# A change to a kernel

A Trainium2 kernel in raw Bass. Each change is traced through the code before it is run; then its result is given, and at the end why.

## The inputs

From the reference program:

~~~python
D_MODEL = 1024
BATCH = 1
SEQ = 512
DEPTH = 1
CHUNK = 64
Q_BLOCK = 2 * CHUNK
MIX_WIDTH = D_MODEL
POOL_WIDTH = MIX_WIDTH // 2
POOL_WINDOWS = (2, 4, 8, 16)
POOL_GROUP = POOL_WIDTH // len(POOL_WINDOWS)
ATTN_WIDTH = MIX_WIDTH - POOL_WIDTH
ATTN_HEADS = 8
HEAD_DIM = ATTN_WIDTH // ATTN_HEADS
IN_WIDTH = POOL_WIDTH + 3 * ATTN_WIDTH + ATTN_HEADS
PEER_HEADS = 8
PEER_KEYS = 128
PEER_EXPERTS = PEER_KEYS * PEER_KEYS
PEER_QUERY = 256
PEER_TOPK = 16
PEER_TOKEN_BLOCK = 128
EPS = 1e-6
kernel_name = "hybrid_pool_fox_peer_block"
_drawn_inputs = setup_inputs
def setup_inputs(seed: int = 0) -> dict:
    key = jax.random.key(seed)
    ks = jax.random.split(key, 16)
    f32 = jnp.float32
    nrm = lambda k, shape, s: jax.random.normal(k, shape, f32) * s
    return {
        "x": jax.random.normal(ks[0], (BATCH, SEQ, D_MODEL), f32),
        "norm1_g": 1.0 + nrm(ks[1], (DEPTH, D_MODEL), 0.02),
        "w_in": nrm(ks[2], (DEPTH, D_MODEL, IN_WIDTH), D_MODEL ** -0.5),
        "b_forget": jax.random.uniform(ks[3], (DEPTH, ATTN_HEADS), f32, 1.0, 4.0),
        "q_norm_g": 1.0 + nrm(ks[4], (DEPTH, ATTN_HEADS, HEAD_DIM), 0.02),
        "k_norm_g": 1.0 + nrm(ks[5], (DEPTH, ATTN_HEADS, HEAD_DIM), 0.02),
        "w_pool": nrm(ks[6], (DEPTH, len(POOL_WINDOWS), POOL_GROUP, POOL_GROUP), POOL_GROUP ** -0.5),
        "pool_scale": 1.0 + nrm(ks[7], (DEPTH, POOL_WIDTH), 0.02),
        "w_out": nrm(ks[8], (DEPTH, MIX_WIDTH, D_MODEL), MIX_WIDTH ** -0.5),
        "norm2_g": 1.0 + nrm(ks[9], (DEPTH, D_MODEL), 0.02),
        "w_query": nrm(ks[10], (DEPTH, D_MODEL, PEER_HEADS * PEER_QUERY), D_MODEL ** -0.5),
        "peer_sub_keys": nrm(ks[11], (DEPTH, 2, PEER_KEYS, PEER_QUERY // 2), (PEER_QUERY // 2) ** -0.5),
        "expert_u": nrm(ks[12], (DEPTH, PEER_EXPERTS, D_MODEL), D_MODEL ** -0.5),
        "expert_v": nrm(ks[13], (DEPTH, PEER_EXPERTS, D_MODEL), PEER_HEADS ** -0.5),
    }
def setup_inputs(seed=0):
    import zlib
    import numpy as np
    out = dict(_drawn_inputs(seed))
    spreads = {}
    factors = {'q_norm_g': 17.762, 'k_norm_g': 17.301, 'pool_scale': 8.341, 'norm2_g': 12.949}
    for name, (base, spread) in spreads.items():
        noise = np.random.default_rng([zlib.crc32(name.encode()), seed]).standard_normal(out[name].shape)
        drawn = base * np.exp(spread * noise) if base else spread * noise
        out[name] = __import__('jax').numpy.asarray(drawn.astype(out[name].dtype))
    for name, factor in factors.items():
        out[name] = (out[name] * factor).astype(out[name].dtype)
    return out
~~~

## The kernel

This version passes the check below. Parts that the changes do not touch are left out, as marked.

~~~python
import concourse.bass as bass
from concourse import mybir
from contextlib import ExitStack
F32 = mybir.dt.float32
F32R = mybir.dt.float32r
U32 = mybir.dt.uint32
BF16 = mybir.dt.bfloat16
ALU = mybir.AluOpType
ACT = mybir.ActivationFunctionType
AX = mybir.AxisListType
P = 128
T = 512
D = 1024
KD = D // P
TB = T // P
HEADS, DH = 8, 64
WINDOWS = (2, 4, 8, 16)
PH = 8
TOPK = 16
NKEY = 128
NCH = 128
PAD = 16
EPS = 1e-6
LOWEST = -3.0e38
VALUES = (0, 1, 2, 3)
F_W, F_LOW = 4, 32
QK_W = tuple(range(5, 13))
POOL_W, OUT_W, EARLY_W = 13, 17, 25
UP_EARLY = 4
NQ = 2 * PH
QUERY_W = EARLY_W + UP_EARLY
UP_W = QUERY_W + NQ
V_W = UP_W + NCH - UP_EARLY
END_W = V_W + NCH
RAW, SPLIT = 3, 4
FIRST = P
DT = T - FIRST
DB = DT // P
ROWS = 8
PICKS = PH * TOPK
GROUP = 4
GROUPS = DT // GROUP
HALF = 64
HALVES = DT // HALF
KEPT = 2
SENT = HALVES - KEPT
HALF_GROUPS = HALF // GROUP
QUAD = 4
QUADS = NCH // QUAD
LOADS = 3
VRAW = 7
UPS_RETR, UPS_SOFT, UPS_GATE = 64, 6, 48
UP_SOFT = UP_EARLY + UPS_RETR
UP_GATE = UP_SOFT + UPS_SOFT
UP_REST = UP_GATE + UPS_GATE
CHUNK_GROUPS = GROUPS // UPS_GATE
DOTS_ROUND = 8
DOTS_RETR = 32
DOTS_WAIT, DOTS_SOFT = 5, 11
DOTS_GATE = DOTS_RETR + DOTS_SOFT
SPLITS_ON_POOL = True
PIECES = 8
LINE = 512
LEFT_EDGE = 2176
C_ID, C_MASK, C_IOTA, C_BLOCK, C_ONES, C_CNT = 0, 128, 256, 384, 512, 640
N_CONST = 704
G1, G2, QG, KG, PS, BF = 0, 8, 16, 20, 24, 28
N_VEC = 128
def program(nc, xvT, wst, consts, w_pool, keysT, uT, u, v, out):
    g_dram = nc.dram_tensor("gates_dram", (SENT, P, NCH, HALF), F32, kind="Internal").ap()
    a_dram = nc.dram_tensor("a_dram", (NCH // 2, P, 2, DT), F32, kind="Internal").ap()
    f_dram = nc.dram_tensor("forget_dram", (HEADS, T), F32, kind="Internal").ap()
# ... lines 73 to 75 left out
    with ctx:
        def sb(name, shape, dt=F32, where=ctx, side=None):
            return where.enter_context(nc.sbuf_tensor(name, shape, dt, side=side))
        def sem(name):
            return ctx.enter_context(nc.semaphore(name))
# ... lines 81 to 96 left out
        gt = [sb(f"gt{i}", [P, SENT, QUAD * HALF], F32, late, "right") for i in (1, 2)]
        wf = [sb(f"wf{i}", [P, QUAD, DT], F32, late, "right") for i in (1, 2)]
        Wh = [sb("Wh1", [P, QUAD, DT], F32R, late, "right")]
        Wl = [sb("Wl1", [P, QUAD, DT], F32R, late, "right")]
        raw = sb("raw", [P, RAW, D])
        wh = sb("wh", [P, SPLIT, D], F32R)
# ... lines 103 to 113 left out
        pT = sb("pT", [P, 2, TB, T], where=mixers)
        fg = pT[0:HEADS, 0, :, :]
        nf = sb("nf", [P, 2, T], where=mixers)
        zc = sb("zc", [P, 2, T], where=mixers)
        sq = sb("sq", [P, 3, T], where=mixers)
        sq_high = sb("sq_high", [P, T], F32R, mixers)
        sq_low = sb("sq_low", [P, T], F32R, mixers)
        blockr = identr
        pm = sb("pm", [P, T], where=mixers)
        newt = sb("newt", [P, T], where=mixers)
        wp = sb("wp", [P, 4, P], where=mixers)
        pad = sb("pad", [P, 3, PAD + T], where=mixers)
        rcol = sb("rcol", [P, TB], where=mixers)
        rrec = sb("rrec", [P, TB, 2], where=mixers)
        mixers.close()
        ups = ExitStack()
        gbuf = sb("gbuf", [P, 2, NCH, HALF], where=ups)
        act_a = sb("act_a", [P, 2, 2, DT], where=ups)
        picked = sb("picked", [P, ROWS, D], where=ups)
        picks = sb("picks", [P, PICKS], U32, ups)
        pick_a = sb("pick_a", [P, PICKS], where=ups)
        gates = ExitStack()
        oh = sb("oh", [P, 2, 2, GROUP, P], where=gates)
        sel = sb("sel", [P, 3, TB, PH, TOPK], where=gates)
        slotT = sb("slotT", [P, 2, DT], where=gates)
        junk = sb("junk", [P, D], BF16, gates)
        gates.close()
        gt.insert(0, sb("gt0", [P, SENT, QUAD * HALF], where=ups))
        wf.insert(0, sb("wf0", [P, QUAD, DT], where=ups))
        Wh.insert(0, sb("Wh0", [P, QUAD, DT], F32R, ups))
        Wl.insert(0, sb("Wl0", [P, QUAD, DT], F32R, ups))
        ups.close()
        retr = ExitStack()
        sc = sb("sc", [P, NQ, TB, NKEY], where=retr)
        qh = sb("qh", [P, 2, T], where=retr)
        sc2 = sb("sc2", [P, 4, NKEY], where=retr)
        kv = sb("kv", [P, 8, TOPK], where=retr)
        ku = sb("ku", [P, 8, TOPK], U32, where=retr)
        kf = sb("kf", [P, 8, TOPK], where=retr)
        cand = sb("cand", [P, 4, TOPK, TOPK], where=retr)
        cand2 = sb("cand2", [P, 4, TOPK * TOPK], where=retr)
        pos = sb("pos", [P, 4, TOPK], U32, where=retr)
        ab = sb("ab", [P, 2, 4, TOPK], U32, where=retr)
        abf = sb("abf", [P, 2, 4, TOPK], where=retr)
        hit = sb("hit", [P, 2, 4, TOPK, TOPK], where=retr)
        best = sb("best", [P, TB, PH, TOPK], where=retr)
        ge = sb("ge", [P, TB, PH, TOPK], where=retr)
        gs = sb("gs", [P, TB, PH], where=retr)
        gr = sb("gr", [P, TB, PH], where=retr)
        retr.close()
        y = gbuf[:, 0, :, :].rearrange("p c t -> p (c t)")
        low = [ctx.enter_context(nc.psum_tensor(f"bank{i}", [P, T], F32)) for i in range(6)]
        wide = ctx.enter_context(nc.psum_tensor("wide", [P, 2 * T], F32))
        bank = low + [wide[:, 0:T], wide[:, T:2 * T]]
        H_BANKS = (0, 3)
        GP = 2
        SS, PV = 2, 3
        S_BANK, PT_BANK = 4, 6
        GATE_BANK, IOTA_BANK = 4, 5
# ... lines 173 to 183 left out
        raw_in = [sem(f"raw_in{i}") for i in range(RAW)]
        v_in = [sem(f"v_in{i}") for i in range(VRAW)]
        w_hi, w_lo, w_used, pool_split = sem("w_hi"), sem("w_lo"), sem("w_used"), sem("pool_split")
        blockr_ready, sq_hi, sq_lo = sem("blockr_ready"), sem("sq_hi"), sem("sq_lo")
        sq_ready, sq_used, ss_done = sem("sq_ready"), sem("sq_used"), sem("ss_done")
        var_ready, ln_ready, root_ready = sem("var_ready"), sem("ln_ready"), sem("root_ready")
        root_squared = sem("root_squared")
        h_ready, h_hi, h_lo = sem("h_ready"), sem("h_hi"), sem("h_lo")
        g_ready, g_hi, g_lo = sem("g_ready"), sem("g_hi"), sem("g_lo")
        col_prod, col_ready = sem("col_prod"), sem("col_ready")
        early_scaled, early_done = sem("early_scaled"), sem("early_done")
        zc_ready, zc_used, v_saved = sem("zc_ready"), sem("zc_used"), sem("v_saved")
        f_taken, f_abs, f_ln, f_done, f_stored = (sem("f_taken"), sem("f_abs"), sem("f_ln"), sem("f_done"),
                                                  sem("f_stored"))
        nf_in = [sem("nf_in0"), sem("nf_in1")]
        s_ready, s_masked, e_ready, p_scaled = sem("s_ready"), sem("s_masked"), sem("e_ready"), sem("p_scaled")
        pt_ready, pt_saved, pv_ready = sem("pt_ready"), sem("pt_saved"), sem("pv_ready")
        att_hi, att_lo = sem("att_hi"), sem("att_lo")
        pool_prod, pool_hi, pool_lo, x1_ready = sem("pool_prod"), sem("pool_hi"), sem("pool_lo"), sem("x1_ready")
        out_done = sem("out_done")
        sc_prod, sc_saved, identr_ready = sem("sc_prod"), sem("sc_saved"), sem("identr_ready")
        gd_ready, ge_ready, sel_ready = sem("gd_ready"), sem("ge_ready"), sem("sel_ready")
        tr_ready, tr_saved = sem("tr_ready"), sem("tr_saved")
        oh_ready, oh_used, gp_used = sem("oh_ready"), sem("oh_used"), sem("gp_used")
        gp_stored = [sem("gp_stored0"), sem("gp_stored1")]
        a_out = [sem("a_out0"), sem("a_out1")]
        picks_ready, rows_t_ready = sem("picks_ready"), sem("rows_t_ready")
        row_in = [sem(f"row_in{i}") for i in range(ROWS)]
        dots_done, pick_gelu, pick_ready = sem("dots_done"), sem("pick_gelu"), sem("pick_ready")
        first_init, first_added = sem("first_init"), sem("first_added")
        x_free = sem("x_free")
        gt_in = [sem(f"gt_in{i}") for i in range(LOADS)]
        at_in = [sem(f"at_in{i}") for i in range(LOADS)]
        wf_ready, W_hi, W_lo = sem("wf_ready"), sem("W_hi"), sem("W_lo")
        v_lo = sem("v_lo")
        y_done, act_copied, dve_copied = sem("y_done"), sem("act_copied"), sem("dve_copied")
        dve_done = sem("dve_done")
        stored = sem("stored")
        FREE_BANKS = 2
        BLOCKS = {1: (0, 1), 2: (2,), 3: (3,)}
        PIECES_OF = {1: ((0, 0), (0, 1), (1, 1)), 2: ((0, 2), (1, 2), (2, 2)), 3: ((0, 3), (1, 3), (2, 3), (3, 3))}
        def pair(c, n):
            norm_a = [(2, "ss", 2 * c + 2), (3, "norm", 2 * c + 2)] if c < 3 else [(4, "poolmix", 0), (5, "mean", 1)]
            norm_b = [(1, "ss", 2 * c + 3), (4, "norm", 2 * c + 3)] if c < 3 else [(1, "poolmix", 1), (7, "mean", 2)]
            if c == 2:
                norm_b.append((7, "mean", 0))
            last = [(1, "turn", (c - 1, 3)), (7, "pv", c - 1)] if c else []
            one = [(0, "score", (c, 1)), (2, "exp", (c, 1)), (3, "scale", (c, 1)), (6, "score", (c, 2))]
            two = [(0, "exp", (c, 2)), (0, "turn", (c, 1)), (0, "scale", (c, 2)), (3, "score", (c, 3)),
                   (5, "exp", (c, 3)), (6, "turn", (c, 2)), (7, "scale", (c, 3))]
            if c < 3:
                one.append((7, "parts", 2 * c + 3))
# ... lines 236 to 239 left out
        def sums(i):
            return [(5, "ss", i), (6, "norm", i)]
# ... lines 242 to 250 left out
        def kind(n):
            return ("f" if n == F_W else "v" if n in VALUES else "qk" if n in QK_W else "pool" if n < OUT_W
                    else "out")
        def z_of(n):
            return QK_W.index(n) if n in QK_W else n - POOL_W + len(QK_W)
        def bank_of(n):
            return n % 2
        def taken(n):
            return {"f": (f_taken, 1), "out": (x1_ready, n - OUT_W + 1)}.get(kind(n)) or (zc_ready, z_of(n) + 1)
        BEGUN, LEFT = (4, 5, 6), (0, 1, 7, 2, 3)
        SQ_QK, SQ_OUT = KD, 2 * KD
        POOL_HI = tuple(range(QK_W[4] + 3, OUT_W + 3)) if SPLITS_ON_POOL else ()
        def made_hi(n):
            return n + 1 - sum(m <= n for m in POOL_HI)
        def block_of(c, b, o):
            return 2 * TB * c + 2 * b + o
        def turned(c, r, o):
            return 6 * c + 2 * (r - 1) + o + 1
        def saved(c, r, o):
            return 8 * c + (2 * (o + 1) if r == 1 else 2 * r + o + 1)
        def a_of(j):
            return act_a[:, (j // 2) % 2, j % 2, :]
        def done_up(j):
            return j - UP_EARLY + NQ + 1
        def by_dve(n):
            return n >= V_W and (n - V_W) % QUAD == QUAD - 1
        def lows(n):
            q, c = divmod(n - V_W, QUAD)
            return n + 1 if n < V_W else q + 1 if by_dve(n) else V_W + (QUAD - 1) * q + c + 1
        def raw_of(n):
            s = (n - V_W) % VRAW
            return raw[:, n % RAW, :] if n < V_W else raw[:, (V_W + s) % RAW, :] if s < RAW else xraw[:, s - RAW, :]
        def landed(n):
            c = n - V_W
            return (raw_in[n % RAW], 16 * (n // RAW + 1)) if n < V_W else (v_in[c % VRAW], 16 * (c // VRAW + 1))
        def picks_after(n):
            retr = [j for j in range(DOTS_RETR) if n == UP_W + 16 + j * 4 // 3]
            soft = [DOTS_RETR + i for i in range(DOTS_SOFT) if n == UP_W + UP_SOFT - 5 - UP_EARLY + i]
            gates = [DOTS_GATE + i for i in range(PICKS - DOTS_GATE)
                     if n == UP_W + UP_GATE - 1 - UP_EARLY + 7 * i // 12]
            downs = [PICKS + i for i in range(PICKS) if n == (V_W + i - 2 if i >= ROWS else V_W - 2 + i // 2)]
            return retr + soft + gates + downs
        def row_in_x(k):
            return (in_x[k // 2] if k else in_row), 16
        block = ctx.enter_context(nc.Block())
        @block.sync
        def _(sp):
            def load_x(i):
                sp.dma_start(x[:, 2 * i:2 * i + 2, :], xT[:, 2 * i:2 * i + 2, :]).then_inc(in_x[i], 16)
            def load_first():
                sp.dma_start(raw[:, 0, 0:T], wst[0][:, 0:T]).then_inc(in_half, 16)
                sp.dma_start(xv[:, 0:N_VEC + T], xvT[:, 0:N_VEC + T]).then_inc(in_row, 16)
                sp.dma_start(raw[:, 0, T:], wst[0][:, T:]).then_inc(raw_in[0], 16)
                sp.dma_start(x[:, 1, :], xT[:, 1, :]).then_inc(in_x[0], 16)
                load_x(1)
            def load_quad(q):
                s, chunks = q % LOADS, slice(QUAD * q, QUAD * q + QUAD)
                if q == 0:
                    sp.wait_ge(oh_used, GROUPS)
                    sp.wait_ge(pick_ready, 1)
                    for half in range(2):
# ... lines 312 to 322 left out
            def weights(n):
                if n < EARLY_W:
                    return wst[n]
                if n < QUERY_W:
                    return uT[n - EARLY_W]
                if n < UP_W:
                    return wst[EARLY_W + n - QUERY_W]
                return uT[UP_EARLY + n - UP_W] if n < V_W else v[n - V_W]
# ... lines 331 to 412 left out
        def _(act):
            split = 0
            def hi_to(last):
                nonlocal split
                while split <= min(last, END_W - 1):
                    n, split = split, split + 1
                    if n in POOL_HI:
                        continue
                    act.wait_ge(*landed(n))
                    if n >= SPLIT:
                        act.wait_ge(w_used, n - SPLIT + 1)
                    part = slice(T, D) if n < 2 else slice(0, D)
                    act.activation(wh[:, n % SPLIT, part], raw_of(n)[:, part], ACT.Copy).then_inc(w_hi, 1)
            def square(i, src):
                if i >= 3:
                    act.wait_ge(sq_used, i - 2)
                act.activation(sq[:, i % 3, :], src, ACT.Square).then_inc(sq_ready, 1)
            def forget(h):
                act.dma_start(nf[:, h % 2, :], f_dram[h:h + 1, :].broadcast_to([P, T])).then_inc(nf_in[h % 2], 16)
            act.preload_act_table_set("natural_log_exp_and_others")
            roots = 0
            for what, i in in_turn:
                if what == "norm1":
                    act.wait_ge(in_half, 16)
                    act.activation(wh[:, 0, 0:T], raw[:, 0, 0:T], ACT.Copy).then_inc(half_hi, 1)
                    act.wait_ge(in_row, 16)
                    act.activation(vec[:, G1:G1 + 2 * KD], vec[:, G1:G1 + 2 * KD], ACT.Copy, scale=D ** 0.5)\
                       .then_inc(gains, 1)
                    act.wait_ge(gains, 1)
                    for k in range(KD):
# ... lines 443 to 445 left out
                        if k == 2:
                            act.wait_ge(*landed(1))
                            act.activation(wh[:, 1, 0:T], raw[:, 1, 0:T], ACT.Copy).then_inc(half_hi, 1)
                            hi_to(1)
                        square(k, x[:, k, :])
                        if k in (0, 3, 5):
                            hi_to((k + 1) // 2)
                elif what == "proj":
# ... lines 454 to 456 left out
                    if kind(n) == "f":
                        act.wait_ge(w_used, F_W + 1)
                        act.activation(fg[:, 2, :], bank[bank_of(n)][F_LOW:F_LOW + HEADS, :], ACT.Copy).then_inc(f_low, 1)
                        act.wait_ge(f_abs, 1)
                        act.activation(fg[:, 1, :], fg[:, 1, :], ACT.Exp).then_inc(f_ln, 1)
# ... lines 462 to 467 left out
                    elif kind(n) in ("qk", "pool"):
# ... lines 469 to 474 left out
                        if kind(n) == "qk":
                            square(SQ_QK + z, bank[bank_of(n)][:, :])
                        act.activation(zc[:, z % 2, :], bank[bank_of(n)][:, :], ACT.Copy).then_inc(zc_ready, 1)
                        if kind(n) == "qk":
                            hi_to(n + 3)
# ... lines 480 to 486 left out
                    elif kind(n) == "out":
# ... lines 488 to 490 left out
                        act.wait_ge(g_ready, KD + m + 1)
                        act.activation(mh[:, m, :], zc[:, m % 2, :], ACT.Copy).then_inc(g_hi, 1)
                elif what == "parts":
                    if i == 2:
                        act.wait_ge(in_consts, 16)
                        act.activation(blockr[:, :], block_ones, ACT.Copy).then_inc(blockr_ready, 1)
                    act.wait_ge(sq_ready, SQ_QK + i + 1)
                    act.wait_ge(sq_used, SQ_QK + i)
                    act.activation(sq_high[:, :], sq[:, (SQ_QK + i) % 3, :], ACT.Copy).then_inc(sq_hi, 1)
                elif what == "poolmix":
                    act.wait_ge(pool_prod, i + 1)
                    act.wait_ge(in_row, 16)
                    act.activation(hh[:, i, :], bank[SS][:, :], ACT.Copy, scale=vec[:, PS + i:PS + i + 1])\
                       .then_inc(pool_hi, 1)
                elif what == "exp":
                    c, r = i
                    for b in BLOCKS[r]:
                        for o in range(2):
                            act.wait_ge(s_masked, block_of(c, b, o) + 1)
                            act.activation(pr[:, o, b, 0:(b + 1) * P], pr[:, o, b, 0:(b + 1) * P], ACT.Exp,
                                           bias=rmin[:, b, o:o + 1], scale=-1.0, accum_out=rsum[:, b, o:o + 1])\
                               .then_inc(e_ready, 1)
                    if r == 3 and c < 3:
                        forget(2 * c + 2)
                        forget(2 * c + 3)
                elif what == "turn":
# ... lines 517 to 519 left out
                    for o in range(2):
                        from_ = bank[PT_BANK + o]
                        act.wait_ge(pt_ready, turned(c, r, o))
                        if r == 1:
                            act.activation(pT[:, o, 0, 0:2 * P], from_[:, 0:2 * P], ACT.Copy).then_inc(pt_saved, 1)
                            act.activation(pT[:, o, 1, P:2 * P], from_[:, 2 * P:3 * P], ACT.Copy).then_inc(pt_saved, 1)
                        else:
                            act.activation(pT[:, o, 0:r + 1, r * P:(r + 1) * P],
                                           from_[:, 0:(r + 1) * P].rearrange("p (k q) -> p k q", k=r + 1), ACT.Copy)\
                               .then_inc(pt_saved, 1)
                elif what == "pv":
                    act.wait_ge(pv_ready, i + 1)
                    act.activation(hh[:, 4 + i, :], bank[PV][:, :], ACT.Copy).then_inc(att_hi, 1)
                if what == "norm1":
                    hi_to(SPLIT)
                if what in ("norm1", "ss", "norm2"):
                    act.wait_ge(var_ready, roots + 1)
                    act.activation(root[:, :], bank[SS][:, :], ACT.Ln).then_inc(ln_ready, 1)
                    act.wait_ge(ln_ready, roots + 1)
                    act.activation(root[:, :], root[:, :], ACT.Exp, scale=-0.5).then_inc(root_ready, 1)
                    act.wait_ge(root_ready, roots + 1)
                    act.activation(newt[:, :], root[:, :], ACT.Square).then_inc(root_squared, 1)
# ... lines 542 to 544 left out
                if what == "norm2":
                    for k in range(KD):
# ... lines 547 to 549 left out
                        if k in (0, 3, 6):
                            hi_to(EARLY_W + 3 + k // 3)
                        act.activation(hh[:, k, :], bank[H_BANKS[k % 2]][:, :], ACT.Copy).then_inc(h_hi, 1)
                if what == "early":
                    for j in range(UP_EARLY):
                        act.wait_ge(early_scaled, j + 1)
                        act.activation(a_of(j), bank[S_BANK + j][:, 0:DT], ACT.Gelu).then_inc(early_done, 1)
                        hi_to(EARLY_W + j + SPLIT)
                        if j % 2:
                            act.wait_ge(early_done, j + 1)
                            act.dma_start(a_dram[j // 2], act_a[:, j // 2, :, :]).then_inc(a_out[j // 2], 16)
            act.wait_ge(in_consts, 16)
            act.activation(identr[:, :], ident, ACT.Copy).then_inc(identr_ready, 1)
            act.sem_inc(gp_used, FREE_BANKS)
            def save_scores(k):
                act.wait_ge(sc_prod, k + 1)
                act.activation(sc[:, k, :, :].rearrange("p b k -> p (b k)"), bank[S_BANK + k % 2][:, :], ACT.Copy)\
                   .then_inc(sc_saved, 1)
            for k in range(NQ):
                n = QUERY_W + k
                act.wait_ge(w_used, n + 1)
                if k >= 2:
                    act.wait_ge(sc_prod, k - 1)
                act.activation(qh[:, k % 2, :], bank[n % 2][:, :], ACT.Copy).then_inc(out_done, 1)
                hi_to(n + SPLIT)
                if k:
                    save_scores(k - 1)
            save_scores(NQ - 1)
            def up(j):
                n = UP_W + j - UP_EARLY
                if j % 2 == 0:
                    act.wait_ge(a_out[(j // 2) % 2], 16 * (j // 4))
                act.wait_ge(w_used, n + 1)
                act.activation(a_of(j), bank[n % 2][:, 0:DT], ACT.Gelu).then_inc(out_done, 1)
                hi_to(n + SPLIT)
                if j % 2:
                    act.wait_ge(out_done, done_up(j))
                    act.dma_start(a_dram[j // 2], act_a[:, (j // 2) % 2, :, :]).then_inc(a_out[(j // 2) % 2], 16)
            for j in range(UP_EARLY, UP_SOFT):
                up(j)
            act.wait_ge(gd_ready, 1)
            act.activation(ge[:, :, :, :], best[:, :, :, :], ACT.Exp).then_inc(ge_ready, 1)
            for j in range(UP_SOFT, UP_GATE - 1):
                up(j)
            for a in range(2):
                act.wait_ge(tr_ready, a + 1)
                act.activation(slotT[:, a, 0:DT], bank[S_BANK + a][:, 0:DT], ACT.Copy).then_inc(tr_saved, 1)
            act.wait_ge(tr_saved, 2)
            act.activation(bank[IOTA_BANK][:, 0:P], iota, ACT.Copy).then_inc(tr_saved, 1)
            up(UP_GATE - 1)
            for j in range(UP_GATE, UP_REST):
                for g in range(CHUNK_GROUPS * (j - UP_GATE), CHUNK_GROUPS * (j - UP_GATE + 1)):
                    half, at = g // HALF_GROUPS, GROUP * (g % HALF_GROUPS)
                    if at == 0 and half >= 2:
                        act.wait_ge(gp_stored[half % 2], 16 * PIECES * (half // 2))
                    act.wait_ge(oh_used, g + 1)
                    act.activation(gbuf[:, half % 2, :, at:at + GROUP],
                                   bank[GP + g % 2][:, :].rearrange("j (t i) -> j i t", t=GROUP), ACT.Copy)\
                       .then_inc(gp_used, 1)
                up(j)
                full, piece = divmod(CHUNK_GROUPS * (j - UP_GATE + 1) // (HALF_GROUPS // PIECES), PIECES)
                if 1 <= full <= SENT:
                    half, rows = full - 1, slice(piece * NCH // PIECES, (piece + 1) * NCH // PIECES)
                    if piece == 0:
                        act.wait_ge(gp_used, FREE_BANKS + HALF_GROUPS * full)
                    act.dma_start(g_dram[half, :, rows, :], gbuf[:, half % 2, rows, :])\
                       .then_inc(gp_stored[half % 2], 16)
            act.wait_ge(dots_done, PICKS)
            act.activation(pick_a[:, :], pick_a[:, :], ACT.Gelu).then_inc(pick_gelu, 1)
            def weights_hi(q):
                if q >= 2:
                    act.wait_ge(w_used, V_W + QUAD * (q - 1))
                act.wait_ge(wf_ready, 2 * (q + 1))
                act.activation(Wh[q % 2][:, :, :], wf[q % LOADS][:, :, :], ACT.Copy).then_inc(W_hi, 1)
            for j in range(UP_REST, NCH):
                if j == NCH - 1:
# ... lines 626 to 631 left out
            for b in range(DB):
                act.wait_ge(y_done, 2 * b + 2)
                act.activation(y[:, (1 + b) * D + T:(2 + b) * D], bank[2 * b + 1][:, :], ACT.Copy).then_inc(act_copied, 1)
        @block.tensor
        def _(pe):
            def three(dst, ah, al, bh, bl, start, stop):
                pe.matmul(dst, ah, bh, start=start, stop=False)
                pe.matmul(dst, ah, bl, start=False, stop=False)
                return pe.matmul(dst, al, bh, start=False, stop=stop)
            def project(dst, s, right_h, right_l, between=None, order=range(KD), at=slice(0, T), first=0, last=KD - 1):
                for k in order:
                    if between is not None:
                        between(k)
                    done = three(dst, wh[:, s, k * P:(k + 1) * P], wl[:, s, k * P:(k + 1) * P],
                                 right_h[:, k, at], right_l[:, k, at], k == first, k == last)
                if order[-1] == last:
                    done.then_inc(w_used, 1)
            def sum_square(i):
                if i < 2:
                    pe.wait_ge(sq_ready, SQ_QK + i + 1)
                    done = pe.matmul(bank[SS][:, :], block_ones, sq[:, (SQ_QK + i) % 3, :], start=True, stop=True)
                else:
                    pe.wait_ge(blockr_ready, 1)
                    pe.wait_ge(sq_lo, i - 1)
                    pe.matmul(bank[SS][:, :], blockr[:, :], sq_high[:, :], start=True, stop=False)
                    done = pe.matmul(bank[SS][:, :], blockr[:, :], sq_low[:, :], start=False, stop=True)
                done.then_inc(sq_used, 1)
            def sum_all(used):
                pe.wait_ge(sq_used, used)
                pe.matmul(bank[SS][:, :], ones, newt[:, :], start=True, stop=True).then_inc(ss_done, 1)
# ... lines 662 to 665 left out
            def free_bank(n):
                if bank_of(n) in last_in_bank:
                    pe.wait_ge(*taken(last_in_bank[bank_of(n)]))
                last_in_bank[bank_of(n)] = n
            def run(what, i, inner):
# ... lines 671 to 680 left out
                elif what == "proj":
# ... lines 682 to 711 left out
                    def between(k):
                        if n == OUT_W and k < 4:
                            pe.wait_ge(pool_lo, k + 1)
                        elif n == OUT_W:
                            pe.wait_ge(att_lo, k - 3)
                        for at, w, j in inner:
                            if at == k:
                                run(w, j, [])
                    begun = n in (OUT_W, OUT_W + 1)
                    if kd == "f":
                        for k in range(KD):
                            at = slice(k * P, (k + 1) * P)
                            pe.matmul(bank[bank_of(n)][:, :], wl[:, n % SPLIT, at], mh[:, k, :], start=(k == 0),
                                      stop=False)
                            last = pe.matmul(bank[bank_of(n)][:, :], wh[:, n % SPLIT, at], ml[:, k, :], start=False,
                                             stop=(k == KD - 1))
                        last.then_inc(w_used, 1)
# ... lines 729 to 749 left out
                elif what == "score":
# ... lines 751 to 757 left out
                    for b in BLOCKS[r]:
                        at = P if b == 1 else 0
                        for o in range(2):
                            rows = slice(DH * o, DH * o + DH)
                            last = pe.matmul(bank[S_BANK + o][:, at:at + (b + 1) * P], qn[rows, c, b * P:(b + 1) * P],
                                             kn[rows, c, 0:(b + 1) * P], start=True, stop=True)
                        last.then_inc(s_ready, 1)
                elif what == "turn":
                    c, r = i
                    pe.wait_ge(p_scaled, block_of(c, BLOCKS[r][-1], 1) + 1)
                    for o in range(2):
                        if r > 1:
                            pe.wait_ge(pt_saved, saved(c, r - 1, o))
                        elif c:
                            pe.wait_ge(pt_saved, saved(c - 1, 3, o))
                        for at, (key, b) in enumerate(PIECES_OF[r]):
                            last = pe.transpose(bank[PT_BANK + o][:, at * P:(at + 1) * P],
                                                pr[:, o, b, key * P:(key + 1) * P], ident)
                        last.then_inc(pt_ready, 1)
                elif what == "pv":
# ... lines 778 to 781 left out
                    for key in range(TB):
                        for o in range(2):
                            at = slice(c * P + DH * o, c * P + DH * o + DH)
                            last = pe.matmul(bank[PV][DH * o:DH * o + DH, key * P:T], vs[:, key, at],
                                             pT[:, o, key, key * P:T], start=(key == 0), stop=(key == TB - 1))
                    last.then_inc(pv_ready, 1)
                elif what == "early":
                    def first_early(k):
                        if k == KD - 3:
                            sum_all(3 * KD)
                        pe.wait_ge(g_lo, KD + k + 1)
                    for j in range(UP_EARLY):
                        pe.wait_ge(w_lo, EARLY_W + j + 1)
                        project(bank[S_BANK + j][:, 0:DT], (EARLY_W + j) % SPLIT, mh, ml,
                                first_early if j == 0 else None, at=slice(FIRST, T))
            for stage in stages:
                if stage[:2] not in [("proj", n) for n in VALUES[:3]]:
# ... lines 799 to 801 left out
            def scores(k):
                pe.wait_ge(out_done, k + 1)
                pe.wait_ge(early_done, UP_EARLY)
                if k >= 2:
                    pe.wait_ge(sc_saved, k - 1)
                for b in range(TB):
                    last = pe.matmul(bank[S_BANK + k % 2][:, b * P:(b + 1) * P], qh[:, k % 2, b * P:(b + 1) * P],
                                     keys[:, k % 2, :], start=True, stop=True)
                last.then_inc(sc_prod, 1)
            for k in range(NQ):
# ... lines 812 to 818 left out
                if k == 3:
                    pe.wait_ge(identr_ready, 1)
                    for kk in range(KD):
                        at = slice(kk * P, (kk + 1) * P)
                        pe.matmul(wide[:, at], hh[:, kk, 0:FIRST], identr[:, :], start=(kk % 4 == 0), stop=False)
                        last = pe.matmul(wide[:, at], hl[:, kk, 0:FIRST], identr[:, :], start=False,
                                         stop=(kk % 4 == 3))
                    last.then_inc(rows_t_ready, 1)
            scores(NQ - 1)
            def up(n, static, between=None):
                pe.wait_ge(w_lo, n + 1)
                pe.wait_ge(out_done, n - (QUERY_W + 1))
                project(bank[static % 2][:, 0:DT], static % SPLIT, hh, hl, between, at=slice(FIRST, T))
            def ups_of(first, count):
                static = UP_W + first - UP_EARLY
                with pe.Fori(0, count // SPLIT) as it:
                    for i in range(SPLIT):
                        up(it * SPLIT + (static + i), static + i)
                for n in range(static + count - count % SPLIT, static + count):
                    up(n, n)
            def turn(a):
                for b in range(DB):
                    last = pe.transpose(bank[S_BANK + a % 2][:, b * P:(b + 1) * P],
                                        sel[:, a, 1 + b, :, :].rearrange("p h k -> p (h k)"), ident)
                last.then_inc(tr_ready, 1)
            def turn_gates(k):
                if k == KD - 1:
                    pe.wait_ge(tr_saved, 1)
                    turn(2)
            ups_of(UP_EARLY, UPS_RETR + UPS_SOFT - 1)
            pe.wait_ge(sel_ready, 1)
            pe.wait_ge(sc_saved, NQ)
            turn(0)
            turn(1)
            last_soft = UP_W + UP_GATE - 1 - UP_EARLY
            up(last_soft, last_soft, turn_gates)
            with pe.Fori(0, UPS_GATE // SPLIT) as it:
                for i in range(SPLIT):
                    def frames(k):
                        if k % 4 != 2:
                            return
                        of = CHUNK_GROUPS * i + k // 4
                        group = it * (CHUNK_GROUPS * SPLIT) + of
                        pe.wait_ge(oh_ready, group + 1)
                        pe.wait_ge(gp_used, group + 1)
                        for t in range(GROUP):
                            last = pe.matmul(bank[GP + of % 2][:, t * P:(t + 1) * P], oh[:, of % 2, 1, t, :],
                                             oh[:, of % 2, 0, t, :], start=True, stop=True)
                        last.then_inc(oh_used, 1)
                    static = UP_W + UP_GATE - UP_EARLY + i
                    up(it * SPLIT + static, static, frames)
            ups_of(UP_REST, NCH - UP_REST)
            def residual(b, done):
                for half in range(2):
                    for kk in range(4):
                        last = pe.matmul(bank[done + half][:, kk * P:(kk + 1) * P], x[:, 4 * half + kk, b * P:(b + 1) * P],
                                         ident, start=(kk == 0), stop=(b == 0 and kk == 3), is_transpose=True)
                return last
            pe.wait_ge(gp_used, FREE_BANKS + GROUPS)
            pe.wait_ge(oh_ready, GROUPS)
            residual(2, 2)
            residual(3, 4)
            pe.wait_ge(dots_done, PICKS)
            residual(0, 6).then_inc(first_init, 1)
            pe.wait_ge(out_done, done_up(NCH - 1))
            residual(1, 0).then_inc(x_free, 1)
            def quad(q, s, last):
                pe.wait_ge(W_lo, q + 1)
                for c in range(QUAD):
                    static = V_W + QUAD * s + c
                    if c == QUAD - 1:
                        pe.wait_ge(v_lo, q + 1)
                    else:
                        pe.wait_ge(w_lo, q * (QUAD - 1) + (V_W + c + 1))
                    end = last and c == QUAD - 1
                    for b in range(DB):
                        for half in range(2):
                            at, d = slice(b * P, (b + 1) * P), slice(half * T, (half + 1) * T)
                            done = three(bank[2 * b + half][:, :], Wh[s][:, c, at], Wl[s][:, c, at],
                                         wh[:, static % SPLIT, d], wl[:, static % SPLIT, d], False, end)
                            if end:
                                done.then_inc(y_done, 1)
                    if not end:
                        done.then_inc(w_used, 1)
            with pe.Fori(0, QUADS // 2 - 1) as it:
                for s in range(2):
                    quad(it * 2 + s, s, False)
            for s in range(2):
                quad(QUADS - 2 + s, s, s == 1)
        @block.vector
        def _(dve):
            count = 0
            def lo_part(i, k, hi_done, lo_done, high, low, whole):
                dve.wait_ge(hi_done, i + 1)
                dve.tensor_tensor(low[:, k, :], whole, high[:, k, :].bitcast(F32), ALU.subtract)\
                   .then_inc(lo_done, 1)
            def step(instruction):
                nonlocal count
                count += 1
                instruction.then_inc(dve_done, 1)
            def fence():
                dve.wait_ge(dve_done, count)
# ... lines 921 to 927 left out
            def add_square(k, i):
                if k:
                    dve.wait_ge(sq_ready, i + 1)
                if k == 1:
                    dve.tensor_tensor(bank[SS][:, :], sq[:, (i - 1) % 3, :], sq[:, i % 3, :], ALU.add).then_inc(sq_used, 2)
                elif k:
                    dve.wait_ge(sq_used, i)
                    dve.tensor_tensor(newt[:, :] if k == KD - 1 else bank[SS][:, :], bank[SS][:, :], sq[:, i % 3, :],
                                      ALU.add).then_inc(sq_used, 1)
            def times_gain(i, g, high, low):
                k = i % KD
                if i % KD >= 2:
                    dve.wait_ge(g_lo, i - 1)
                dve.tensor_scalar(zc[:, k % 2, :], x[:, k, :], vec[:, g + k:g + k + 1], None, ALU.mult)\
                   .then_inc(g_ready, 1)
                add_square(k, k if i < KD else SQ_OUT + k)
                lo_part(i, k, g_hi, g_lo, high, low, zc[:, k % 2, :])
            def low_weights(n, part):
                dve.tensor_tensor(wl[:, n, part], raw[:, n, part], wh[:, n, part].bitcast(F32), ALU.subtract)\
                   .then_inc(early_lo, 1)
            for what, i in in_turn:
# ... lines 949 to 1087 left out
                elif what == "score":
# ... lines 1089 to 1096 left out
                    for o in range(2):
                        if r == 1:
                            edge = bank[S_BANK + o][:, :].rearrange("p (g n) -> p g n", g=2)[:, :, 0:P]
                            step(dve.tensor_tensor(edge, edge, mask.unsqueeze(1).broadcast_to([P, 2, P]), ALU.add))
                        else:
                            edge = bank[S_BANK + o][:, r * P:(r + 1) * P]
                            step(dve.tensor_tensor(edge, edge, mask, ALU.add))
                    fence()
                    for b in blocks:
                        at, size = P if b == 1 else 0, (b + 1) * P
                        for o in range(2):
                            dve.tensor_tensor_reduce(pr[:, o, b, 0:size], bank[S_BANK + o][:, at:at + size],
                                                     nf[:, o, 0:size], 1.0, -LOWEST, ALU.add, ALU.min,
                                                     rmin[:, b, o:o + 1]).then_inc(s_masked, 1)
                elif what == "scale":
                    c, r = i
                    first, end = BLOCKS[r][0], BLOCKS[r][-1] + 1
# ... lines 1114 to 1125 left out
            def dot(j):
                if j == 0:
                    dve.wait_ge(rows_t_ready, 1)
                dve.wait_ge(row_in[j % ROWS], 16 * (j // ROWS + 1))
                if j:
                    dve.wait_ge(dots_done, j)
                dve.scalar_tensor_tensor(junk[:, :], picked[:, j % ROWS, :], 1.0, wide[:, :], ALU.mult, ALU.mult,
                                         accum_out=pick_a[:, j:j + 1]).then_inc(dots_done, 1)
            def retrieve(b, hg, dots):
# ... lines 1135 to 1156 left out
                kf2 = kf[:, :, :].rearrange("p (h a) k -> p h a k", a=2)
                step(dve.tensor_tensor(cand[:, :, :, :], kv2[:, :, 0, :].unsqueeze(3).broadcast_to(square_),
                                       kv2[:, :, 1, :].unsqueeze(2).broadcast_to(square_), ALU.add))
                step(dve.tensor_copy(kf[:, :, :], ku[:, :, :]))
                fence()
# ... lines 1162 to 1183 left out
                for a in range(2):
                    step(dve.tensor_tensor(hit[:, a], abf[:, a].unsqueeze(3).broadcast_to(square_),
                                           iota[:, 0:TOPK].unsqueeze(1).unsqueeze(1).broadcast_to(square_),
                                           ALU.is_equal))
                fence()
                for a in range(2):
                    step(dve.tensor_tensor(hit[:, a], hit[:, a], kf2[:, :, a, :].unsqueeze(2).broadcast_to(square_),
                                           ALU.mult))
                fence()
# ... lines 1193 to 1210 left out
            narrow = [P, TB * PH, TOPK]
            flat_best, flat_e = (a[:, :, :, :].rearrange("p b h k -> p (b h) k") for a in (best, ge))
            flat_s, flat_r = (a[:, :, :].rearrange("p b h -> p (b h)") for a in (gs, gr))
            step(dve.tensor_copy(flat_s, flat_best[:, :, 0:1].rearrange("p n a -> p (n a)")))
            fence()
            dve.tensor_tensor(flat_best, flat_best, flat_s.unsqueeze(2).broadcast_to(narrow), ALU.subtract)\
               .then_inc(gd_ready, 1)
            for j in range(DOTS_RETR, DOTS_RETR + DOTS_WAIT):
                dot(j)
            dve.wait_ge(ge_ready, 1)
            step(dve.tensor_reduce(flat_s, flat_e, AX.X, ALU.add))
            fence()
            step(dve.reciprocal(flat_r, flat_s))
            fence()
            dve.tensor_tensor(sel[:, 2, :, :, :].rearrange("p b h k -> p (b h) k"), flat_e,
                              flat_r.unsqueeze(2).broadcast_to(narrow), ALU.mult).then_inc(sel_ready, 1)
            for j in range(DOTS_RETR + DOTS_WAIT, DOTS_GATE):
                dot(j)
            dve.wait_ge(tr_saved, 3)
            for g in range(GROUPS):
                s, at = g % 2, slice(GROUP * g, GROUP * g + GROUP)
                if g >= 2:
                    dve.wait_ge(oh_used, g - 1)
                both = [P, 2, GROUP, P]
                step(dve.tensor_tensor(oh[:, s], bank[IOTA_BANK][:, 0:P].unsqueeze(1).unsqueeze(1).broadcast_to(both),
                                       slotT[:, 0:2, at].unsqueeze(3).broadcast_to(both), ALU.is_equal))
                if g % 9 != 8 and g < GROUPS - 1:
                    dot(DOTS_GATE + g - g // 9)
                fence()
                if g == 0:
                    dve.wait_ge(tr_ready, 3)
                dve.tensor_tensor(oh[:, s, 0], oh[:, s, 0],
                                  bank[GATE_BANK][:, at].unsqueeze(2).broadcast_to([P, GROUP, P]), ALU.mult)\
                   .then_inc(oh_ready, 1)
            dve.wait_ge(pick_gelu, 1)
            dve.tensor_tensor(pick_a[:, :], pick_a[:, :], sel[:, 2, 0, :, :].rearrange("p h k -> p (h k)"), ALU.mult)\
               .then_inc(pick_ready, 1)
            def add_row(i):
                j = PICKS + i
                dve.wait_ge(row_in[j % ROWS], 16 * (j // ROWS + 1))
                if i:
                    dve.wait_ge(first_added, i)
                else:
                    dve.wait_ge(pick_ready, 1)
                    dve.wait_ge(first_init, 1)
                dve.scalar_tensor_tensor(wide[:, :], picked[:, j % ROWS, :], pick_a[:, i:i + 1], wide[:, :],
                                         ALU.mult, ALU.add).then_inc(first_added, 1)
            def split_lo(c):
                n = V_W + c
                dve.wait_ge(w_hi, made_hi(n))
                dve.tensor_tensor(wl[:, n % SPLIT, :], raw_of(n), wh[:, n % SPLIT, :].bitcast(F32), ALU.subtract)\
                   .then_inc(v_lo, 1)
            def product(q, halves):
                s = q % LOADS
                of = wf[s][:, :, halves[0] * HALF:halves[1] * HALF].rearrange("p c (h t) -> p c h t", t=HALF)
                if halves[0] < SENT:
                    dve.wait_ge(gt_in[s], 16 * (q // LOADS + 1))
                    dve.wait_ge(at_in[s], 16 * (q // LOADS + 1))
                    gates_of = gt[s][:, :, :].rearrange("p h (c t) -> p c h t", c=QUAD)
                else:
                    gates_of = gbuf[:, :, QUAD * q:QUAD * q + QUAD, :].rearrange("p h c t -> p c h t")
                dve.tensor_tensor(of, gates_of, of, ALU.mult).then_inc(wf_ready, 1)
            def weights_lo(q):
                dve.wait_ge(wf_ready, 2 * (q + 1))
                dve.wait_ge(W_hi, q + 1)
                dve.tensor_tensor(Wl[q % 2][:, :, :], wf[q % LOADS][:, :, :], Wh[q % 2][:, :, :].bitcast(F32),
                                  ALU.subtract).then_inc(W_lo, 1)
            dve.wait_ge(gp_used, FREE_BANKS + GROUPS)
            for halves in ((0, SENT), (SENT, HALVES)):
                product(0, halves)
# ... lines 1281 to 1301 left out
_OUT = "out_dram"
def _constants(np):
    c = np.zeros((P, N_CONST), np.float32)
    p = np.arange(P)
    c[:, C_ID:C_ID + P] = np.eye(P)
    c[:, C_MASK:C_MASK + P] = np.where(p[None, :] <= p[:, None], 0.0, 1.0e30)
    c[:, C_IOTA:C_IOTA + P] = p[None, :]
    c[:, C_BLOCK:C_BLOCK + P] = p[:, None] // DH == p[None, :] // DH
    c[:, C_ONES:C_ONES + P] = 1.0
    for g, w in enumerate(WINDOWS):
        c[:, C_CNT + PAD * g:C_CNT + PAD * (g + 1)] = 1.0 / np.minimum(np.arange(PAD) + 1, w)
    return c
def kernel(x, norm1_g, w_in, b_forget, q_norm_g, k_norm_g, w_pool, pool_scale, w_out,
# ... lines 1315 to 1321 left out
    def column_chunks(w):
        n = w.shape[1] // P
        return w.reshape(KD, P, n, P).transpose(2, 1, 0, 3).reshape(n, P, KD * P)
# ... lines 1325 to 1348 left out
    aps = [nc.dram_tensor(n, v.shape, mybir.dt.from_np(v.dtype), kind="ExternalInput").ap() for n, v in ins.items()]
    aps.append(nc.dram_tensor(_OUT, (TB, P, D), F32, kind="ExternalOutput").ap())
# ... lines 1351 to 1354 left out
~~~

## The check

Each version is built for the chip and then run in the instruction-level simulator with its race detector on. The run must end, and the outputs must be finite and agree with the reference within bounds. A version can fail by a data race, a semaphore race, a deadlock, NaN or inf, wrong values, a read of memory that it has not written, or a refusal by the build. The simulator fills memory that was never written with NaN and refuses most reads of bytes that still belong to an earlier tile.

## Change 1, to the kernel above

~~~diff
--- before.py
+++ after.py
@@ -135,7 +135,7 @@
         gates = ExitStack()
         oh = sb("oh", [P, 2, 2, GROUP, P], where=gates)
         sel = sb("sel", [P, 3, TB, PH, TOPK], where=gates)
-        slotT = sb("slotT", [P, 2, DT], where=gates)
+        slotT = sb("slotT", [P, 3, DT], where=gates)
         junk = sb("junk", [P, D], BF16, gates)
         gates.close()
         gt.insert(0, sb("gt0", [P, SENT, QUAD * HALF], where=ups))
@@ -205,6 +205,7 @@
         gd_ready, ge_ready, sel_ready = sem("gd_ready"), sem("ge_ready"), sem("sel_ready")
         tr_ready, tr_saved = sem("tr_ready"), sem("tr_saved")
         oh_ready, oh_used, gp_used = sem("oh_ready"), sem("oh_used"), sem("gp_used")
+        oh_equal, oh_scaled = sem("oh_equal"), sem("oh_scaled")
         gp_stored = [sem("gp_stored0"), sem("gp_stored1")]
         a_out = [sem("a_out0"), sem("a_out1")]
         picks_ready, rows_t_ready = sem("picks_ready"), sem("rows_t_ready")
@@ -597,7 +598,15 @@
             act.wait_ge(tr_saved, 2)
             act.activation(bank[IOTA_BANK][:, 0:P], iota, ACT.Copy).then_inc(tr_saved, 1)
             up(UP_GATE - 1)
+            act.wait_ge(tr_ready, 3)
+            act.activation(slotT[:, 2, 0:DT], bank[GATE_BANK][:, 0:DT], ACT.Copy).then_inc(tr_saved, 1)
+            act.wait_ge(tr_saved, 4)
             for j in range(UP_GATE, UP_REST):
+                odd = CHUNK_GROUPS * (j - UP_GATE) + 1
+                act.wait_ge(oh_equal, odd // 2 + 1)
+                for t in range(GROUP):
+                    act.activation(oh[:, odd % 2, 0, t, :], oh[:, odd % 2, 0, t, :], ACT.Copy,
+                                   scale=slotT[:, 2, GROUP * odd + t:GROUP * odd + t + 1]).then_inc(oh_scaled, 1)
                 for g in range(CHUNK_GROUPS * (j - UP_GATE), CHUNK_GROUPS * (j - UP_GATE + 1)):
                     half, at = g // HALF_GROUPS, GROUP * (g % HALF_GROUPS)
                     if at == 0 and half >= 2:
@@ -859,7 +868,10 @@
                             return
                         of = CHUNK_GROUPS * i + k // 4
                         group = it * (CHUNK_GROUPS * SPLIT) + of
-                        pe.wait_ge(oh_ready, group + 1)
+                        if of % 2:
+                            pe.wait_ge(oh_scaled, it * (GROUP * SPLIT) + GROUP * (i + 1))
+                        else:
+                            pe.wait_ge(oh_ready, it * SPLIT + (i + 1))
                         pe.wait_ge(gp_used, group + 1)
                         for t in range(GROUP):
                             last = pe.matmul(bank[GP + of % 2][:, t * P:(t + 1) * P], oh[:, of % 2, 1, t, :],
@@ -875,7 +887,8 @@
                                          ident, start=(kk == 0), stop=(b == 0 and kk == 3), is_transpose=True)
                 return last
             pe.wait_ge(gp_used, FREE_BANKS + GROUPS)
-            pe.wait_ge(oh_ready, GROUPS)
+            pe.wait_ge(oh_ready, GROUPS // 2)
+            pe.wait_ge(oh_scaled, GROUP * (GROUPS // 2))
             residual(2, 2)
             residual(3, 4)
             pe.wait_ge(dots_done, PICKS)
@@ -1232,10 +1245,16 @@
                 if g >= 2:
                     dve.wait_ge(oh_used, g - 1)
                 both = [P, 2, GROUP, P]
-                step(dve.tensor_tensor(oh[:, s], bank[IOTA_BANK][:, 0:P].unsqueeze(1).unsqueeze(1).broadcast_to(both),
-                                       slotT[:, 0:2, at].unsqueeze(3).broadcast_to(both), ALU.is_equal))
+                equal = dve.tensor_tensor(oh[:, s], bank[IOTA_BANK][:, 0:P].unsqueeze(1).unsqueeze(1).broadcast_to(both),
+                                          slotT[:, 0:2, at].unsqueeze(3).broadcast_to(both), ALU.is_equal)
+                if g % 2:
+                    equal.then_inc(oh_equal, 1)
+                else:
+                    step(equal)
                 if g % 9 != 8 and g < GROUPS - 1:
                     dot(DOTS_GATE + g - g // 9)
+                if g % 2:
+                    continue
                 fence()
                 if g == 0:
                     dve.wait_ge(tr_ready, 3)
~~~

### Trace

1. The hunks, in order.
- `slotT` grows to `[P, 3, DT]`; `junk` moves up behind it.
- New semaphores `oh_equal`, `oh_scaled`.
- ScalarE copies `bank[GATE_BANK]` (bank 4) into `slotT[:, 2]`, then waits `tr_saved >= 4`.
- ScalarE, per `j`, waits on `oh_equal` and scales `oh[:, 1, 0, t, :]` in place, four times, each adding 1 to `oh_scaled`.
- TensorE `frames` waits on `oh_scaled` for odd `of`, on a halved `oh_ready` for even.
- TensorE before `residual` waits `oh_ready >= 48` and `oh_scaled >= 192`.
- VectorE: odd `g` increments `oh_equal` and skips the fence and the multiply.

2. Constants. DT = 384, GROUPS = 96, UPS_GATE = 48, CHUNK_GROUPS = 2, SPLIT = 4, UP_SOFT = 68, UP_GATE = 74, UP_REST = 122. With jj = j - 74 from 0 to 47, `odd` = 2jj + 1 runs 1 to 95, and `odd % 2` is always 1.

3. Space and aliasing. The growth is 384 × 4 = 1536 bytes. A total cannot be formed, since some allocations are left out. `gates.close()` precedes `gt0`, `wf0`, `Wh0`, `Wl0`, so these overlay the gate tensors. The gate group was 8192 + 6144 + 3072 + 2048 = 19456 bytes and becomes 20992. The overlay is 4096 + 3 × 6144 = 22528 bytes, so the peak of `ups` does not rise.

Does the shift hit `retr`? `retr` opens after `ups.close()` and starts where `gbuf` starts. Its size is 32768 + 4096 + 2048 + 1536 + 4096 + 4096 + 256 + 1024 + 8192 + 4096 + 256 = 62464 bytes, inside `gbuf`'s 65536. The gate tensors lie beyond it.

Relative to the start of `oh`, `slotT[:, 2]` is bytes 17408 to 18944 and `junk` is now 18944 to 20992. `Wl0` spans 16384 to 22528 and covers both, as it covered the old `junk` (17408 to 19456). `weights_lo(0)` writes `Wl0` after `W_hi >= 1`. `weights_hi` is issued on ScalarE after the gate loop, and VectorE has passed `gp_used >= 98`. The final `gp_used` increments follow `oh_used >= 96`, which follows `oh_scaled >= 192`. So every ScalarE read of `slotT[:, 2]` has completed. `gt0` overlays `oh`, and `load_quad` waits `oh_used >= GROUPS` for q = 0; the rest of `load_quad` is left out.

4. The new read of bank 4. `turn(2)` writes `bank[S_BANK + 0]`, columns 0 to 384, and raises `tr_ready` to 3. ScalarE waits for 3, so the bytes are written. The next TensorE writes to bank 4 are in `residual(3, 4)`, behind `oh_scaled >= 192`, which lies after the copy. Write against read is closed both ways.

Is another engine on bank 4 at that moment? VectorE at g = 0 runs `dve.wait_ge(tr_ready, 3)` and then `tensor_tensor(oh[:, s, 0], oh[:, s, 0], bank[GATE_BANK][:, at]...)`, reading columns 0 to 4 on all 128 partitions. Its earlier waits are `tr_saved >= 3`, the `row_in` and `dots_done` waits in `dot`, and `fence()` on `dve_done`. The value 3 is reached by the iota copy, which ScalarE issues before `up(73)`. VectorE never waits for `tr_saved >= 4`. On ScalarE the copy follows `up(73)`, which waits on `w_used`, `w_hi` inputs and `out_done`, and then `tr_ready >= 3`. None of these comes from the g = 0 multiply. The two reads of bank 4 are unordered.

VectorE's next bank 4 read, at g = 2, waits `oh_used >= 1`. In `frames` that needs only `oh_ready >= 1` and `gp_used >= 1`, the latter met by `sem_inc(gp_used, FREE_BANKS)`. It too is unordered against the copy. At g = 4 the wait `oh_used >= 3` includes group 1, which needed `oh_scaled >= 4`, so from there the copy is complete.

The Trainium skill, "PSUM — Partial Sum Buffer", states that two engines on one bank and quadrant at once raise `PSUM_COLLISION`, a ScalarE read against a VectorE read included, even on disjoint columns. This is a bank conflict that no semaphore prevents.

In time: `turn(2)` is issued at k = 7 of the last soft projection, so `tr_ready` reaches 3 shortly before `w_used`. VectorE then multiplies g = 0 at once, while ScalarE first runs a Gelu and `hi_to`. The g = 2 multiply comes after TensorE's first `frames`, about when ScalarE reaches the copy. Overlap is plausible, and the missing order holds on every schedule.

5. Semaphore counts. `oh_equal` gains 1 per odd g; after g = odd it holds odd // 2 + 1: 1 at g = 1, 24 at g = 47, 48 at g = 95. ScalarE's wait matches. On TensorE, jj = 4·it + i. At k = 2, `of` = 2i and the wait is `oh_ready >= jj + 1`, the count after g = 2jj. At k = 6, `of` = 2i + 1 and the wait is 16·it + 4(i + 1) = 4(jj + 1): 4 first, 192 at it = 11, i = 3. Both totals equal the waits before `residual`.

Can `oh_scaled` run past a pending wait? Scaling of group 2jj + 3 needs its `is_equal`, which waits `oh_used >= 2jj + 2`, after TensorE has used group 2jj + 1. Each semaphore has one incrementing engine.

6. Deadlock. ScalarE at jj = 0 waits `oh_equal >= 1`. VectorE reaches g = 1 after `tr_ready >= 3`, with no `oh_used` wait below g = 2, and `dot(43)` needs a row load from lines left out. At general jj, ScalarE waits for the `is_equal` of 2jj + 1, which waits `oh_used >= 2jj`. Group 2jj − 1 needed `oh_scaled >= 4jj` and `gp_used >= 2jj`, both from earlier trips. The dot that precedes it, of g = 2jj, has index 43 + g − g // 9; for jj = 47 it is 127. `picks_after` places gate pick i at chunk 73 + 7i // 12, so pick 127 sits at chunk 122. ScalarE now waits on it before `up(121)`, where earlier it only needed `oh_used >= 96`, which itself required that dot through `oh_ready` for g = 94. The requirement stays within the same trip, so the printed waits form no cycle.

7. Accesses to `oh`. The rewrite of slot 1 at g + 2 waits `oh_used >= g + 1`, after ScalarE's four writes. The four activations touch separate `t` slices. TensorE's read of `oh[:, 1, 1]` is ordered through `oh_equal` and then `oh_scaled`. The skipped `fence()` guarded only the multiply that is also skipped, and `count` is not raised for odd g.

8. Operands and values. The scale is a `[P, 1]` SBUF pointer on `ACT.Copy`, the form `poolmix` uses, and `tr_saved >= 4` orders it after its write. Column 4·odd + t, at most 383, is the gate VectorE broadcast from `bank[GATE_BANK][:, at]`. The products are equal.

9. Weighing. Counts, values, space and liveness close on printed lines. The one open point is step 4: ScalarE's copy of bank 4 has no order against VectorE's reads at g = 0 and g = 2, and on ScalarE it comes before any other changed code. The forecast is a PSUM bank conflict reported as a data race. A pass remains possible if the detector ignores two reads of one bank.

Verdict before the run: it fails with a data race (chance of passing: 38 in 100).

### Result

The version failed with a data race.

~~~text
PsumBankConflict: PSUM bank conflict (core 0): Activation READ(bank4) and the earlier DVE READ(bank4) both use PSUM bank 4, partitions 0-31, and nothing orders them: the earlier instruction is DVE instruction #925 and engine Activation is only synchronized with DVE instructions through #916.
Prior Instruction I-8756 : DVE TensorTensor wait:S[tr_ready]>=3 out=[dt.float32@oh_set:[[2048, 128], [1, 512]]] in=[dt.float32@oh_set:[[2048, 128], [1, 512]], dt.float32@bank4_set:[[512, 128], [1, 4], [0, 128]]] op=AluOpType.mult  update:S[oh_ready]++1
Current Instruction I-3480 : ACT Activation wait:S[tr_ready]>=3 out=[dt.float32@slotT_set+768:[[1152, 128], [1, 384]]] in=[dt.float32@bank4_set:[[512, 128], [1, 384]], 0, 1, 0] func=ActivationFunctionType.Copy  update:S[tr_saved]++1
~~~

## Trying a fix

Step 4 found this fault: DVE #925 is the g = 0 multiply reading `bank4`, and the Activation instruction is the new 384-column copy, synchronized only through DVE #916. A repair must order the copy before every VectorE read; raising VectorE's existing g = 0 wait covers g = 2 too.

~~~diff
--- before.py
+++ after.py
@@ -1258,5 +1258,5 @@
                 fence()
                 if g == 0:
-                    dve.wait_ge(tr_ready, 3)
+                    dve.wait_ge(tr_saved, 4)
                 dve.tensor_tensor(oh[:, s, 0], oh[:, s, 0],
                                   bank[GATE_BANK][:, at].unsqueeze(2).broadcast_to([P, GROUP, P]), ALU.mult)\
~~~

The fourth `tr_saved` increment is the copy's own, and the copy waits for `turn(2)`, so both bank 4 orders close. The new risk is a cycle: the copy needs `up(73)`, its projection and weight loads, but printed lines show no need for the g = 0 multiply. The wait stays after `dot(43)`, so row slots keep moving. No space or total changes; left-out load lines and later conflicts hidden by this stop remain the doubt. Chance of passing: 82 in 100.

The patched version passed the check.

The run confirms that waiting for the copy's own `tr_saved` increment removes the report and that the run ends; the patched version was not run on a chip. The sentence above that a repair must order the copy before every VectorE read asks too much: it is enough that each VectorE read of bank 4 is ordered against the copy, before it or after it, or no longer touches the bank. The patch cures the fault and keeps the whole change. It gives up the overlap of the g = 0 multiply with `up(UP_GATE - 1)` on ScalarE and the copy. Another place to mend is the multiply's operand: reading `slotT[:, 2, at]` behind the same wait, not run.

## Why change 1 failed

The Trainium skill, "PSUM — Partial Sum Buffer", counts a read against a read as a collision. Before the change, ScalarE's earlier copy of that bank was ordered by `pe.wait_ge(tr_saved, 1)` and `dve.wait_ge(tr_saved, 3)`, and no printed ScalarE access followed `turn(2)`. On a chip, overlapping reads would raise `PSUM_COLLISION`, status 1004, with mostly wrong data for the readers (not run on a chip).

The trace in hindsight. The forecast was right. Step 4 decided it by noting that VectorE never waits for `tr_saved >= 4`, and it holds. The second unordered read it named, at g = 2, is closed in the patched version by the same wait.

Steps 3 and 6 rested in part on left-out allocations, `load_quad` and row loads; the patched version passed with them in place. The first result settles step 9's doubt: the detector reports two reads of one bank.

To carry over. When a change adds a ScalarE or VectorE access to a PSUM bank that the other engine also accesses in the same 32-partition quadrant, check that semaphore waits order the two accesses, even when both are reads. A shared wait on the producing TensorE instruction orders neither against the other.
